# A change to a kernel

A Trainium2 kernel in Tile. Each change is traced through the code before it is run; then its result is given, and at the end why.

## The inputs

From the reference program:

~~~python
D_MODEL = 1024
BATCH = 1
SEQ = 1024
DEPTH = 2
DEC_BATCH = 1
DEC_SEQ = 32
PAST_LEN = 1024
CHUNK = 64
Q_BLOCK = 128
D_MIX = D_MODEL
A_HEADS = 8
A_HALF = 32
A_VDIM = 2 * A_HALF
B_HEADS = 4
B_DIM = 64
B_LEFT_CHUNKS = 8
B_REL_CLIP = 128
C_HEADS = 4
C_NOPE = 64
C_ROPE = 32
C_VDIM = 64
C_Q_LORA = 256
C_KV_LORA = 128
ROPE_THETA = 10000.0
T5_BUCKETS = 32
T5_MAX_DIST = 128
MEM_LEN = 256
M_HEADS = 4
M_DIM = 64
D_FF = 2816
CONV_W = 3
EPS = 1e-6
NEG = -1e30
N_MIX_PRE, N_MIX_POST, N_X_PRE, N_X_POST, N_F_PRE, N_F_POST, N_MEM = 0, 1, 2, 3, 4, 5, 6
N_NORMS = 7
IN_SIZES = (A_HEADS * 2 * A_HALF, A_HEADS * 2 * A_HALF, A_HEADS * A_VDIM,
            B_HEADS * B_DIM, B_HEADS * B_DIM, B_HEADS * B_DIM,
            C_Q_LORA, C_KV_LORA, C_ROPE)
IN_OFFSETS = tuple(int(v) for v in np.cumsum(IN_SIZES)[:-1])
D_IN = sum(IN_SIZES)
kernel_name = 'hybrid_chunk_stream_encoder_step'
~~~

The reference program's inputs, by name, type and shape:

~~~text
x_prompt: float32 [1, 1024, 1024]
x_sample: float32 [1, 32, 1024]
cache_a_k: float32 [2, 1, 1024, 8, 64]
cache_a_v: float32 [2, 1, 1024, 8, 64]
cache_b_k: float32 [2, 1, 512, 4, 64]
cache_b_v: float32 [2, 1, 512, 4, 64]
cache_c_latent: float32 [2, 1, 1024, 128]
cache_c_rope_k: float32 [2, 1, 1024, 32]
cache_mem_k: float32 [2, 1, 256, 4, 64]
cache_mem_v: float32 [2, 1, 256, 4, 64]
state_ffn_conv: float32 [2, 1, 2, 2816]
mem_prompt: float32 [1, 256, 1024]
w_in: float32 [2, 1024, 2720]
w_out: float32 [2, 1024, 1024]
norms: float32 [2, 7, 1024]
diff_lambda: float32 [2, 4, 32]
diff_subln: float32 [2, 64]
t5_bias: float32 [32, 8]
band_rel_bias: float32 [2, 4, 257]
mla_q_norm: float32 [2, 256]
mla_w_uq: float32 [2, 256, 384]
mla_kv_norm: float32 [2, 128]
mla_w_ukv: float32 [2, 128, 512]
w_xq: float32 [2, 1024, 256]
w_mk: float32 [2, 1024, 256]
w_mv: float32 [2, 1024, 256]
w_xo: float32 [2, 256, 1024]
w_gate: float32 [2, 1024, 2816]
w_up: float32 [2, 1024, 2816]
conv_w: float32 [2, 3, 2816]
conv_b: float32 [2, 2816]
w_down: float32 [2, 2816, 1024]
~~~

## The kernel

This version passes the check below. Parts that the changes do not touch are left out, as marked.

~~~python
import math
from collections import deque
from contextlib import ExitStack
import numpy as np
import concourse.bass as bass
import concourse.tile as tile
from concourse import mybir
F32 = mybir.dt.float32
F32R = mybir.dt.float32r
AF = mybir.ActivationFunctionType
ALU = mybir.AluOpType
AX = mybir.AxisListType
DEPTH, S, SD, T = 2, 1024, 32, 1056
KT = 8
FT = 22
MEM = 256
EPS = 1e-6
BIG = 1e30
CH = [(0, 352), (352, 352), (704, 352)]
W = 352
XC = [(i * 264, 264) for i in range(4)]
XW = 264
NQ = S // 128
C_NORM, C_SUB, C_QN, C_KVN, C_CONV, C_STATE = 0, 112, 114, 118, 120, 296
NCST = 384
class Enc:
    pipe = []
    def __init__(self, ctx, tc, io):
        self.tc, self.nc, self.io = tc, tc.nc, io
        self.n = 0
        self.sb = ctx.enter_context(tc.tile_pool(name="sb", bufs=1))
        self.pp = ctx.enter_context(tc.tile_pool(name="pp", bufs=1, space=bass.MemoryType.PSUM))
        self.dr = ctx.enter_context(tc.tile_pool(name="dr", bufs=1, space=bass.MemoryType.DRAM))
    BUFS = dict(X=16, V=4, op=4, vr=1, e0=2, e1=1, s=1, b=1, wr=2, wh=3, wl=3, zn=2, ob=2, st=2, qt=3, sm=8,
                strip=2, sst=1, qb=1, sg=1, kn=2, vn=3, sel=3)
    COLS = dict(X=T, V=T, op=T, vr=T + 2, e0=T + 2, e1=T + 2, s=2 * T, b=4 * T, wr=1024, wh=1024, wl=1024, zn=3 * W, ob=512, st=XW,
                qt=2 * XW, sm=8, strip=256, sst=160, qb=256, sg=256, kn=128, vn=256, sel=128)
    def t(self, tag, dt=F32):
        self.n += 1
        return self.sb.tile([128, self.COLS[tag]], dt, tag=tag, bufs=self.BUFS[tag], name=f"{tag}_{self.n}")
    def const(self, shape, name, dt=F32):
        return self.sb.tile(shape, dt, tag=name, bufs=1, name=name)
    PB = dict(g=2, sc=2, tr=2)
    def ps(self, tag):
        self.n += 1
        cols = 1024 if tag == "sc" else 512
        return self.pp.tile([128, cols], F32, tag=tag, bufs=self.PB[tag], name=f"ps_{tag}_{self.n}")
    def dram(self, shape, name, dt=F32):
        return self.dr.tile(shape, dt, tag=name, bufs=1, name=name)
    def dma(self, out, in_):
        return self.nc.sync.dma_start(out, in_)
    def dma_r(self, out, in_):
        return self.nc.gpsimd.dma_start(out, in_)
    def hi(self, eng, out, in_, scale=None):
        nc = self.nc
        if eng == "act":
            if scale is None:
                nc.scalar.activation(out, in_, AF.Copy)
            else:
                nc.scalar.activation(out, in_, AF.Copy, scale=scale)
        elif eng == "dve":
            if scale is None:
                nc.vector.tensor_copy(out, in_)
            else:
                nc.vector.tensor_scalar(out, in_, scale, None, op0=ALU.mult)
        else:
            nc.gpsimd.tensor_copy(out, in_)
    def lo(self, eng, out, in_, hi, scale=None):
        nc = self.nc
        h = hi.bitcast(F32)
        if scale is not None:
            nc.vector.scalar_tensor_tensor(out, in_, scale, h, op0=ALU.mult, op1=ALU.subtract)
        elif eng == "dve":
            nc.vector.tensor_sub(out, in_, h)
        else:
            nc.gpsimd.tensor_sub(out, in_, h)
    def weights(self, src, n=1024, eng="act", rows=128, dest=None):
        raw = self.t("wr")
        self.dma(raw[:rows, :n], src)
        h, lo = dest or (self.t("wh", F32R), self.t("wl", F32R))
        self.hi(eng, h[:rows, :n], raw[:rows, :n])
        self.lo("pool", lo[:rows, :n], raw[:rows, :n], h[:rows, :n])
        return h, lo
    def mm3(self, out, pairs):
        nc = self.nc
        n = len(pairs)
        for i, (wh, wl, xh, xl) in enumerate(pairs):
            nc.tensor.matmul(out, wh, xh, start=(i == 0), stop=False)
            nc.tensor.matmul(out, wh, xl, start=False, stop=False)
            nc.tensor.matmul(out, wl, xh, start=False, stop=(i == n - 1))
    def ln_exp_set(self):
        nc = self.nc
        return nc.scalar.add_instruction(mybir.InstLoadActFuncSet(name=nc.get_next_instruction_name(), act_func_set_id=6))
    def rstd(self, ps, d, r):
        nc = self.nc
        nc.scalar.activation(r, ps, AF.Ln, bias=self.eps, scale=1.0 / d)
        nc.scalar.activation(r, r, AF.Exp, scale=-0.5)
        return r
    def inv_rms(self, tiles, ones, d, w=W, work=None, r=None):
# ... lines 100 to 113 left out
    def setup(self):
        nc, io = self.nc, self.io
        self.cst = self.const([128, NCST], "cst")
        self.dma(self.cst, io["cst"])
        self.ones = self.const([128, 128], "ones")
        nc.vector.memset(self.ones, 1.0)
        self.small = self.const([128, 8], "small")
        self.eps = self.small[:, 0:1]
        nc.vector.memset(self.eps, EPS)
    def setup_attention(self):
        nc, io = self.nc, self.io
        self.ident = self.const([128, 128], "ident")
        self.dma(self.ident, io["ident"])
        self.bd = self.const([128, 128], "bd")
        self.dma(self.bd, io["bd"])
        self.nlam, self.sub = self.small[:, 1:3], self.small[:, 3:5]
        z = self.t("ob")
        lm = z[:, :256]
        src = io["lam"]
        self.dma(lm, bass.AP(tensor=src.tensor, offset=src.offset, ap=[[0, 128], [1, 256]]))
        l4 = lm.rearrange("p (l a b) -> p l a b", l=DEPTH, a=4)
        pr = z[:, 256:384].rearrange("p (l a b) -> p l a b", l=DEPTH, a=2)
        for a in range(2):
            nc.vector.tensor_mul(pr[:, :, a], l4[:, :, 2 * a], l4[:, :, 2 * a + 1])
        sm = self.t("sm")
        nc.vector.reduce_sum(sm[:, 0:4], pr.rearrange("p l a b -> p (l a) b"), axis=AX.X)
        nc.scalar.activation(sm[:, 0:4], sm[:, 0:4], AF.Exp)
        for l in range(DEPTH):
            li = 0.8 - 0.6 * math.exp(-0.3 * l)
            nc.vector.tensor_sub(self.nlam[:, l : l + 1], sm[:, 2 * l + 1 : 2 * l + 2], sm[:, 2 * l : 2 * l + 1])
            nc.vector.tensor_scalar(self.nlam[:, l : l + 1], self.nlam[:, l : l + 1], li, None, op0=ALU.subtract)
            nc.vector.tensor_scalar(self.sub[:, l : l + 1], self.cst[:, C_SUB + l : C_SUB + l + 1],
                                    1.0 - li, None, op0=ALU.mult)
        t5 = self.t("sm")
        self.dma(t5[:32, :8], io["t5"])
        dsel = self.t("ob")[:32, :384]
        self.dma(dsel, io["dsel"])
        p = self.ps("tr")[:8, :384]
        nc.tensor.matmul(p, t5[:32, :8], dsel, start=True, stop=True)
        va = self.t("ob")[:8, :384]
        nc.vector.tensor_copy(va, p)
        self.stripA = self.make_strip(va, 8, "sA")
    def strip_b(self, l):
        nc = self.nc
        tb, v = self.t("ob"), self.t("ob")[:4, :384]
        self.dma(tb[:4, :257], self.io["band"][l])
        nc.vector.memset(v, 0.0)
        nc.vector.tensor_scalar(v[:, 127:383], tb[:4, 0:256], tb[:4, 0:1], -1.0, op0=ALU.subtract, op1=ALU.mult)
        self.stripB = self.make_strip(v, 4, f"sB{l}")
    def make_strip(self, v, h, name):
        d = self.dram([h, 384], name + "v")
        self.dma(d[:, :], v)
        b = self.dram([h, 128, 384], name)
        s = d[:, :]
        self.dma(b[:, :, :], bass.AP(tensor=s.tensor, offset=s.offset, ap=[[384, h], [0, 128], [1, 384]]))
        return b
    def strip_ap(self, b, h, rows, n, nh=None):
        s = b[:, :, :]
        ap = [[383, rows], [1, n]]
        if nh:
            ap = [[128 * 384, nh]] + ap
        return bass.AP(tensor=s.tensor, offset=s.offset + h * 128 * 384 + 127, ap=ap)
    def strip(self, b, h):
        s = self.t("strip")
        self.dma(s, self.strip_ap(b, h, 128, 256))
        self.nc.gpsimd.memset(s[0:64, 192:256], BIG)
        return s
    def mem_setup(self):
        nc, io = self.nc, self.io
        raw = self.t("s")[:, : KT * MEM]
        self.dma(raw, io["mem"])
        mt = [raw[:, k * MEM : k * MEM + MEM] for k in range(KT)]
        w = self.t("e0")
        rs = self.inv_rms(mt, self.ones, 1024.0, MEM, [w[:, i * MEM : i * MEM + MEM] for i in range(4)])
        yield
        self.mk, self.mv = [], []
        for l in range(DEPTH):
            h = [self.t("V", F32R) for _ in range(2)]
            lo = [self.t("V", F32R) for _ in range(2)]
            mn = []
            for k in range(KT):
                g = self.gain(l, 6, k)
                x = self.t("st")[:, :MEM]
                nc.vector.scalar_tensor_tensor(x, mt[k], g, rs, op0=ALU.mult, op1=ALU.mult)
                sl = slice((k % 4) * MEM, (k % 4 + 1) * MEM)
                self.hi("act", h[k // 4][:, sl], x)
                self.lo("pool", lo[k // 4][:, sl], x, h[k // 4][:, sl])
                mn.append((h[k // 4][:, sl], lo[k // 4][:, sl]))
            dk = self.dram([128, 2, MEM], f"mk{l}")
            dv = self.dram([128, 2, MEM], f"mv{l}")
            for which, name in ((0, "w_mk"), (1, "w_mv")):
                for m in range(2):
                    wh, wl = self.weights(io[name][l, m])
                    p = self.ps("g")[:, :MEM]
                    self.mm3(p, [(wh[:, k * 128 : k * 128 + 128], wl[:, k * 128 : k * 128 + 128]) + mn[k]
                                 for k in range(KT)])
                    z = self.t("zn")
                    raw = z[:, :MEM]
                    nc.scalar.activation(raw, p, AF.Copy)
                    self.dma(io["o_mk" if which == 0 else "o_mv"][l, m], raw)
                    if which == 0:
                        self.dma(dk[:, m, :], raw)
                    else:
                        q = self.ps("tr")
                        for k in range(2):
                            nc.tensor.transpose(q[:, k * 128 : k * 128 + 128], raw[:, k * 128 : k * 128 + 128], self.ident)
                        tok = z[:, W : W + MEM]
                        nc.scalar.activation(tok, q[:, :MEM], AF.Copy)
                        self.dma(dv[:, :, m * 128 : m * 128 + 128], tok.rearrange("p (k c) -> p k c", k=2))
                    yield
            self.mk.append(dk)
            self.mv.append(dv)
    def gain(self, l, which, k):
        c = C_NORM + l * 56 + which * 8 + k
        return self.cst[:, c : c + 1]
    def prenorm(self, xs, l, which, xh, xl, lo=("pool",)):
        nc = self.nc
        r = self.inv_rms(xs, self.ones, 1024.0, XW)
        for k in range(KT):
            a = self.t("st")
            nc.vector.scalar_tensor_tensor(a, xs[k], self.gain(l, which, k), r, op0=ALU.mult, op1=ALU.mult)
            self.hi("act", xh[k], a)
            self.lo(lo[k % len(lo)], xl[k], a, xh[k])
    def prenorm_late(self, xs, l, which, xh, xl, r=None):
        nc = self.nc
        for k in range(KT):
            g = self.gain(l, which, k)
            nc.scalar.activation(xh[k], xs[k], AF.Identity, scale=g)
            nc.vector.scalar_tensor_tensor(xl[k], xs[k], g, xh[k].bitcast(F32), op0=ALU.mult, op1=ALU.subtract)
        return self.inv_rms(xs, self.ones, 1024.0, XW, r=r)
    def new_x(self):
        return [self.t("X", F32R) for _ in range(KT)], [self.t("X", F32R) for _ in range(KT)]
    def chunk_pages(self, tag="X"):
        if tag == "b":
            b = self.t("b", F32R)
            pages = [b[:, i * T : i * T + T] for i in range(4)]
        else:
            pages = [self.t("X", F32R) for _ in range(4)]
        aps = [[pages[2 * x + k // 4][:, (k % 4) * XW : (k % 4 + 1) * XW] for k in range(KT)] for x in range(2)]
        return aps[0], aps[1]
    def residual(self, src, cs):
        out = []
        for k in range(0, KT, 2):
            x = self.t("qt").rearrange("p (k c) -> p k c", k=2)
            self.dma(x, src[k : k + 2, :, cs].rearrange("k p c -> p k c"))
            out += [x[:, 0], x[:, 1]]
        return out
    def postnorm(self, ys, l, which, xs, out, store=None):
        nc = self.nc
        r = self.inv_rms(ys, self.ones, 1024.0, XW)
        for k in range(KT):
            nc.vector.scalar_tensor_tensor(ys[k], ys[k], self.gain(l, which, k), r, op0=ALU.mult, op1=ALU.mult)
            (nc.gpsimd if k % 2 else nc.vector).tensor_add(out[k], ys[k], xs[k])
            if store:
                self.dma(store(k), out[k])
    def z_tile(self, l, mt, evac, cols=128):
        wh, wl = self.weights(self.io["w_in"][l, mt])
        for c0, w in CH:
            cs = slice(c0, c0 + w)
            p = self.ps("g")[:cols, :w]
            self.mm3(p, [(wh[:, k * 128 : k * 128 + cols], wl[:, k * 128 : k * 128 + cols], self.Xh[k][:, cs], self.Xl[k][:, cs])
                         for k in range(KT)])
            evac(p, c0, cs)
            yield
    def store2(self, d, hl, cs):
        self.dma(d[:, :, cs].rearrange("x p c -> p x c").bitcast(F32), hl.bitcast(F32))
    def stack(self, d, hl, order, n, cs):
        for i, x in enumerate(order):
            self.dma(d[:, i, :, cs].bitcast(F32), hl[:, x].bitcast(F32))
    def z_q(self, l, mt, scale, d, n):
        def evac(p, c0, cs):
            z = self.t("zn", F32R).rearrange("p (x c) -> p x c", x=3)
            self.hi("act", z[:, 0], p, scale)
            self.lo("dve", z[:, 1], p, z[:, 0], scale)
            self.stack(d, z, (0, 1, 0) if n == 32 else (0, 1), n, cs)
        yield from self.z_tile(l, mt, evac)
    def out_cols(self, dst, raw, c0, first):
        a = max(first, c0)
        if a < c0 + W:
            self.dma(dst[:, a - first : c0 + W - first], raw[:, a - c0 : W])
    def z_k(self, l, mt, dst, first, d, n):
        nc = self.nc
        def evac(p, c0, cs):
            z = self.t("zn", F32R).rearrange("p (x c) -> p x c", x=3)
            raw = z[:, 2].bitcast(F32)
            nc.scalar.activation(raw, p, AF.Copy)
            self.out_cols(dst, raw, c0, first)
            self.hi("dve", z[:, 0], raw)
            self.lo("pool", z[:, 1], raw, z[:, 0])
            self.stack(d, z, (0, 0, 1), n, cs)
        yield from self.z_tile(l, mt, evac)
    def z_v(self, l, mt, dst, first, vn, pages):
        nc = self.nc
        raw = self.t("vr")[:, :T]
        def evac(p, c0, cs):
            nc.scalar.activation(raw[:, cs], p, AF.Copy)
        yield from self.z_tile(l, mt, evac)
        self.dma(dst, raw[:, first:T])
        q = self.ps("tr")
        nc.tensor.transpose(q[:32, :128], raw[:, S:T], self.ident)
        q3 = q[:32, :128].rearrange("p (h d) -> p h d", h=2)
        nc.scalar.activation(vn, q3, AF.Copy)
        for j in range(2):
            v = self.t("V", F32R)[:, :1024].rearrange("p (k h c) -> p k h c", k=4, h=2)
# ... lines 318 to 321 left out
            q4 = q.rearrange("p (k h d) -> p k h d", k=4, h=2)
            self.hi("act", v[:, :, :, 0:64], q4)
            self.lo("dve", v[:, :, :, 64:128], q4, v[:, :, :, 0:64])
            pages.append(v)
        yield
    def transposes(self, e, kts, e0):
        out = []
        for g in range(0, len(kts), 4):
            q = self.ps("tr")
            for i, (kt, s) in enumerate(kts[g : g + 4]):
                c = (kt - e0) * 128
                self.nc.tensor.transpose(q[:, i * 128 : i * 128 + 128], e[:, c : c + 128], self.ident)
            out.append(q)
        return out
    def split_banks(self, banks, kts, aT, half):
        for q, g in zip(banks, range(0, len(kts), 4)):
            s0, n = kts[g][1], len(kts[g : g + 4])
            q3 = q[:, : n * 128].rearrange("p (k c) -> p k c", k=n)
            oh = aT[:, 0, s0 : s0 + n, half * 128 : half * 128 + 128]
            ol = aT[:, 1, s0 : s0 + n, half * 128 : half * 128 + 128]
            self.hi("act", oh, q3)
            self.lo("dve", ol, q3, oh)
    def push(self, stages):
        self.pipe.append([0, stages])
        self.step()
    def step(self):
        todo = []
        for u in self.pipe:
            todo += [(place, f) for age, place, f in u[1] if age == u[0]]
            u[0] += 1
        self.pipe = [u for u in self.pipe if any(age >= u[0] for age, _, _ in u[1])]
        for _, f in sorted(todo, key=lambda x: x[0]):
            f()
    def flush(self):
        while self.pipe:
            self.step()
    def finish_unit(self, t, e, P, box, kts, slots, k0, spans, v, tag, out):
        banks = []
        def turn():
            banks.extend(self.transposes(e(), kts, k0))
        def split():
            if t % 2 == 0:
                box.append(self.aT_tile(slots))
            self.split_banks(banks, kts, box[0], t % 2)
        def product():
            a = self.pv_sum(self.pv(v, box[0], spans, tag), slice(0, 64))
            self.dma(out, a)
        return turn, split, product
    def aT_tile(self, n):
        k = 4 if n <= 4 else 8
        a = self.t("s" if n <= 4 else "b", F32R)
        return a[:, : 512 * k].rearrange("p (x k c) -> p x k c", x=2, k=k)
    PORDER = (2, 0, 3, 1)
    def pv(self, v, aT, spans, tag="tr"):
        nc = self.nc
        p = self.ps(tag)[:, :256]
        n = len(spans)
        for i, (kt, s, a, b) in enumerate(spans):
            nc.tensor.matmul(p[:, a:b], v(kt), aT[:, 0, s, a:b], start=(i == 0), stop=False)
            nc.tensor.matmul(p[:, a:b], v(kt), aT[:, 1, s, a:b], start=False, stop=(i == n - 1))
        return p
    def pv_sum(self, p, rows):
        nc = self.nc
        z = self.t("ob")
        tmp = z[0:64, 0:256]
        a = z[rows, 256:512]
        nc.scalar.activation(tmp, p[64:128, :256], AF.Copy)
        nc.vector.tensor_add(a, p[0:64, :256], tmp)
        return a
    def o_split(self, p, hpos, oh, ol, cs):
        r = slice(64 * hpos, 64 * hpos + 64)
        a = self.pv_sum(p, r)
        self.hi("act", oh[r, cs], a)
        self.lo("pool", ol[r, cs], a, oh[r, cs])
    def softmax_tail(self, sc, n, m, e, z):
        self.nc.scalar.activation(e[:, :n], sc, AF.Exp, bias=m, scale=-1.0, accum_out=z)
    def attn_a(self, l, p, qd, kd, pages, od):
        nc = self.nc
        for h2 in range(2):
            h = 2 * p + h2
            head = {}
            for P in self.PORDER:
                box, tiles = [], {}
                spans = [(k, k, 0, 256) for k in range(2 * P + 1)] + [(2 * P + 1, 2 * P + 1, 128, 256)]
                def load(P=P, tiles=tiles, h=h, h2=h2, head=head):
                    if not head:
                        head["strip"] = self.strip(self.stripA, h)
                        for c in range(2):
                            k = head[c] = self.t("op", F32R)
                            self.dma_r(k[:96, :S], kd[2 * h2 + c, :, :, :S].rearrange("x d c -> (x d) c"))
                    qt = tiles["q"] = self.t("qt", F32R)[:, :512].rearrange("p (c q) -> p c q", c=2)
                    self.dma_r(qt[:96], qd[2 * h2 : 2 * h2 + 2, :, :, P * 256 : P * 256 + 256].rearrange("c x d q -> (x d) c q"))
                for t in (2 * P, 2 * P + 1):
# ... lines 415 to 417 left out
                    for cs in ((1, 0),) if n <= 512 else ((1,), (0,)):
# ... lines 419 to 440 left out
                        def weights(n=n, cs=cs, w=w):
                            sm, sc = w["sm"], w.pop("sc")
                            for c in cs:
                                e = w[c] = self.t("e%d" % c)
                                self.softmax_tail(sc[c], n, sm[:, c : c + 1], e, sm[:, 2 + c : 3 + c])
                                nc.vector.reciprocal(sm[:, 2 + c : 3 + c], sm[:, 2 + c : 3 + c])
                                if c:
                                    nc.gpsimd.tensor_scalar(e[:, :n], e[:, :n], sm[:, 3:4], self.nlam[:, l : l + 1],
                                                            op0=ALU.mult, op1=ALU.mult)
                        def combine(n=n, w=w):
                            nc.vector.scalar_tensor_tensor(w[0][:, :n], w[0][:, :n], w["sm"][:, 2:3], w[1][:, :n],
                                                           op0=ALU.mult, op1=ALU.add)
                        stages = [(2, 5, scores), (3, 1, weights)]
                        if t % 2 == 0 and 1 in cs:
                            stages.append((0, 6, load))
                        if 0 in cs:
                            turn, split, product = self.finish_unit(
# ... lines 458 to 461 left out
                            if t % 2:
                                stages.append((6, 4, product))
                        self.push(stages)
                        yield
    def attn_one(self, t, n, k0, get, qkmm, mask, finish, load):
# ... lines 467 to 484 left out
        def weights():
            sm = w["sm"]
            self.e_tags.rotate(-1)
            e = w["e"] = self.t(self.e_tags[0])
            self.softmax_tail(w.pop("sc"), n, sm[:, 0:1], e, sm[:, 1:2])
            nc.vector.reciprocal(sm[:, 1:2], sm[:, 1:2])
            nc.gpsimd.tensor_scalar(e[:, :n], e[:, :n], sm[:, 1:2], 1.0, op0=ALU.mult, op1=ALU.mult)
        turn, split, product = finish(lambda: w["e"])
        stages = [(2, 5, scores), (3, 1, weights), (self.TURN, 0, turn), (self.TURN, 3, split)]
        if t % 2 == 0:
            stages.append((0, 6, load))
        else:
            stages.append((self.TURN + 1, 4, product))
        self.push(stages)
    TURN = 5
    def attn_b(self, l, p, qd, kd, pages, od):
        nc = self.nc
        for h2 in range(2):
            h = 2 * p + h2
            head = {}
            for P in self.PORDER:
                base = max(0, 2 * P - 4)
                tiles, box = {}, []
                def load(P=P, tiles=tiles, h=h, h2=h2, head=head):
                    if not head:
                        head["strip"] = self.strip(self.stripB, h)
                        kh, kl = head["k"] = [self.t("op", F32R) for _ in range(2)]
                        self.dma_r(kh[:, :S], kd[h2, 0:2, :, :S].rearrange("x d c -> (x d) c"))
                        self.dma_r(kl[:64, :S], kd[h2, 2, :, :S])
                    q = tiles["q"] = self.t("qt", F32R)
                    self.dma_r(q[:, :256], qd[h2, :, :, P * 256 : P * 256 + 256].rearrange("x d c -> (x d) c"))
                lo2 = max(0, 2 * P - 3)
                spans = [(k, k - base, 0, 256) for k in range(lo2, 2 * P + 1)]
                if lo2 > base:
                    spans.append((base, 0, 0, 128))
                spans.append((2 * P + 1, 2 * P + 1 - base, 128, 256))
                for t in (2 * P, 2 * P + 1):
                    def qkmm(out, a, b, t=t, tiles=tiles, head=head):
                        kh, kl = head["k"]
                        qs = tiles["q"][:, (t % 2) * 128 : (t % 2) * 128 + 128]
                        nc.tensor.matmul(out, qs, kh[:, a:b], start=True, stop=False)
                        nc.tensor.matmul(out, qs[:64], kl[:64, a:b], start=False, stop=True)
                    def mask(sc, n, t=t):
                        if t >= 4:
                            nc.vector.memset(sc[64:128, 0:64], BIG)
                    k0 = max(0, t - 4)
                    def finish(e, t=t, P=P, box=box, k0=k0, base=base, spans=spans, h2=h2):
                        return self.finish_unit(
                            t, e, P, box, [(k, k - base) for k in range(k0, t + 1)], 2 * P + 2 - base, k0, spans,
                            lambda kt: pages[kt // 4][:, kt % 4, h2, :], "g",
                            od[64 * h2 : 64 * h2 + 64, P * 256 : P * 256 + 256])
# ... lines 536 to 540 left out
        def mask(sc, n):
            nc.vector.memset(sc[0:64, n - 64 : n], BIG)
        for P in self.PORDER:
            tiles, box = {}, []
            def load(P=P, tiles=tiles):
                if not head:
                    k = head["k"] = [self.t("op", F32R) for _ in range(2)]
                    for r in range(2):
                        self.dma_r(k[r][:96, :S], kd[r, h, :, :S])
                q = tiles["q"] = self.t("qt", F32R)[:, :512].rearrange("p (x q) -> p x q", x=2)
                self.dma_r(q[:96], qd[:, h, :, P * 256 : P * 256 + 256].rearrange("x d c -> d x c"))
            spans = [(kt, kt, 0, 256) for kt in range(2 * P + 1)] + [(2 * P + 1, 2 * P + 1, 128, 256)]
            for t in (2 * P, 2 * P + 1):
                def qkmm(out, a, b, t=t, tiles=tiles):
                    q, k = tiles["q"], head["k"]
                    qs = slice((t % 2) * 128, (t % 2) * 128 + 128)
                    nc.tensor.matmul(out, q[:96, 0, qs], k[0][:96, a:b], start=True, stop=False)
                    nc.tensor.matmul(out, q[:96, 0, qs], k[1][:96, a:b], start=False, stop=False)
                    nc.tensor.matmul(out, q[:96, 1, qs], k[0][:96, a:b], start=False, stop=True)
                def finish(e, t=t, P=P, box=box, spans=spans):
                    return self.finish_unit(
                        t, e, P, box, [(k, k) for k in range(t + 1)], 2 * P + 2, 0, spans,
                        lambda kt: pages[kt // 2][:, kt % 2, h, :], "g",
                        od[64 * (h % 2) : 64 * (h % 2) + 64, P * 256 : P * 256 + 256])
                self.attn_one(t, (t + 1) * 128, 0, lambda: head, qkmm, mask, finish, load)
                yield
    def sample_soft(self, Sg, n, pair=None):
        nc = self.nc
        sm = self.t("sm")
        nc.vector.tensor_reduce(sm[:, 0:1], Sg[:, :n], axis=AX.X, op=ALU.min)
        nc.scalar.activation(Sg[:, :n], Sg[:, :n], AF.Exp, bias=sm[:, 0:1], scale=-1.0, accum_out=sm[:, 1:2])
        nc.vector.reciprocal(sm[:, 1:2], sm[:, 1:2])
        d = self.t("sel")
        if pair is None:
            nc.vector.tensor_scalar(d, self.ident, sm[:, 1:2], None, op0=ALU.mult)
            return d
        nc.vector.tensor_scalar(d[0:64, :64], self.ident[0:64, 0:64], sm[0:64, 1:2], None, op0=ALU.mult)
        nc.vector.tensor_scalar(d[64:128, :64], self.ident[64:128, 64:128], sm[64:128, 1:2], pair[64:128],
                                op0=ALU.mult, op1=ALU.mult)
        return d[:, :64]
    def sample_scores(self, Sg, w, mms, c0, strip, n):
        nc = self.nc
        p = self.ps("g")[:, :w]
        for i, (a, b) in enumerate(mms):
            nc.tensor.matmul(p, a, b, start=(i == 0), stop=(i == len(mms) - 1))
        b0 = n - 160 if strip is not None else n
        cut = min(max(b0 - c0, 0), w)
        if cut > 0:
            nc.scalar.activation(Sg[:, c0 : c0 + cut], p[:, :cut], AF.Copy)
        if cut < w:
            s0 = c0 + cut - b0
            nc.vector.tensor_add(Sg[:, c0 + cut : c0 + w], p[:, cut:w], strip[:, s0 : s0 + w - cut])
# ... lines 593 to 611 left out
    def sample_pv(self, parts, nh):
        nc = self.nc
        p = self.ps("tr")
        for i, (a, v) in enumerate(parts):
            for h in range(nh):
                hs = slice(h * 32, h * 32 + 32)
                nc.tensor.matmul(p[0:64, hs], v(h), a[:, hs], start=(i + h == 0), stop=(i == len(parts) - 1 and h == nh - 1))
        p4 = p[0:64, : nh * 32].rearrange("p (m h q) -> p m h q", h=2, q=32)
        o = self.t("sel")[:, : nh * 16].rearrange("p (m q) -> p m q", q=32)
        nc.scalar.activation(o[0:64], p4[:, :, 0], AF.Copy)
        nc.vector.tensor_copy(o[64:128], p4[:, :, 1])
        return o
    def raw(self, src, rows=128, n=1024, tag="wl"):
        t = self.t(tag)[:rows, :n]
        self.dma(t, src)
        return t
    def sample_a(self, l, p, qd, kd, vn, od):
        nc, io = self.nc, self.io
        k = self.raw(io["cak"][l, p])
        qb = self.t("qb")[:, :128]
# ... lines 632 to 635 left out
        sst = self.t("sst")
# ... lines 637 to 659 left out
        yield
    def qb_heads(self, hi, lo):
        qb = self.t("qb")[:, :256].rearrange("p (m c) -> p m c", m=2)
        self.nc.gpsimd.memset(qb, 0.0)
        for h in range(4):
            r = slice(64 * (h % 2), 64 * (h % 2) + 64)
            self.nc.gpsimd.tensor_add(qb[r, h // 2, 32 * h : 32 * h + 32], hi(h // 2)[r], lo(h // 2)[r])
        return qb
# ... lines 668 to 675 left out
        sst = self.t("sst")
        self.dma(sst, self.strip_ap(self.stripB, 0, 32, 160, nh=4))
        yield
        qb = self.qb_heads(lambda m: sg[:, 0, m, 0], lambda m: sg[:, 0, m, 1])
# ... lines 680 to 707 left out
        qb = self.qb_heads(lambda m: sg[:, m, 0], lambda m: sg[:, m, 1])
# ... lines 709 to 752 left out
    def z_cq(self, l, cq):
        nc = self.nc
        for m in range(2):
            def evac(p, c0, cs, m=m):
                raw = self.t("zn")[:, :W]
                nc.scalar.activation(raw, p, AF.Copy)
                self.dma(cq[m, :, cs], raw)
            yield from self.z_tile(l, 18 + m, evac)
    def z_ckv(self, l, lat, kcd):
        nc, io = self.nc, self.io
        def evac_kv(p, c0, cs):
            z = self.t("zn")
            w = [z[:, i * W : i * W + W] for i in range(3)]
            raw = w[0]
            nc.scalar.activation(raw, p, AF.Copy)
            r = self.inv_rms([raw], self.ones, 128.0, work=w[1:])
            nc.vector.scalar_tensor_tensor(raw, raw, self.cst[:, C_KVN + l : C_KVN + l + 1], r, op0=ALU.mult, op1=ALU.mult)
            self.dma(io["o_lat"][l, :, cs], raw)
            self.dma(lat[:, cs], raw)
# ... lines 772 to 786 left out
        yield from self.z_tile(l, 21, evac_pe, cols=64)
    def c_prep(self, l, lat, kcd, out):
        nc, io = self.nc, self.io
        raw = self.t("X")
# ... lines 791 to 810 left out
        wh, wl = self.weights(io["w_uq"][l])
        qd = self.dram([2, 4, 96, T], f"cqd{l}", F32R)
        scale = -(96.0 ** -0.5)
        def load(c0, w):
            cs = slice(c0, c0 + w)
            rt = self.t("X")[:, :W]
            self.dma(rt, io["rope"][:, cs])
            xp = self.t("X")[:, :T].rearrange("p (x c) -> p x c", x=3)
            self.dma(xp[:, 0:2], cq[:, :, cs].rearrange("m p c -> p m c"))
            return [xp[:, m] for m in range(2)], rt
# ... lines 821 to 867 left out
    def proj_chunk(self, ws, xs, c0, w, evac, tags=("g",)):
        cs = slice(c0, c0 + w)
        for m in range(KT):
            ms = slice(m * 128, m * 128 + 128)
            p = self.ps(tags[m % len(tags)])[:, :w]
            self.mm3(p, [(wh[:, ms], wl[:, ms], xh[:, cs], xl[:, cs]) for (wh, wl), (xh, xl) in zip(ws, xs)])
            evac(m, p)
    def accumulate(self, y, first, cs):
        nc = self.nc
        def evac(m, p):
            if first:
                nc.scalar.activation(y[m][:, cs], p, AF.Copy)
            else:
                nc.vector.tensor_add(y[m][:, cs], y[m][:, cs], p)
        return evac
    def proj_group(self, wsrc, xs, y, first, chunks=CH, tags=("g", "tr")):
        ws = [self.weights(s) for s in wsrc]
        for c0, w in chunks:
            self.proj_chunk(ws, xs, c0, w, self.accumulate(y, first, slice(c0, c0 + w)), tags)
    def new_y(self):
        return [self.t("V" if m < 4 else "op") for m in range(KT)]
    @staticmethod
    def seq(*gens):
        for g in gens:
            yield from g
    @staticmethod
    def both(*gens):
        live = list(gens)
        while live:
            for g in list(live):
                try:
                    next(g)
                except StopIteration:
                    live.remove(g)
                else:
                    yield
    @staticmethod
    def merge(main, n, fill, steps, rest=False):
        done = 0
        for i, _ in enumerate(main):
            while done < (i + 1) * steps // n:
                next(fill, None)
                done += 1
        if rest:
            for _ in fill:
                pass
    def mix(self, l):
# ... lines 915 to 920 left out
        def a_qk(p):
            yield from self.z_q(l, 3 * p, sa, zA[p][0], 32)
            yield from self.z_k(l, 3 * p + 1, io["o_ak"][l, p], 0, zA[p][1], 32)
        def a_v(p):
            yield from self.z_v(l, 3 * p + 2, io["o_av"][l, p], 0, vnA[32 * p : 32 * p + 32, 0:2], zA[p][2])
        def b_qk(p):
            yield from self.z_q(l, 12 + 3 * p, sb_, zB[p][0], 64)
            yield from self.z_k(l, 13 + 3 * p, io["o_bk"][l, p], 512, zB[p][1], 64)
        def b_v(p):
            yield from self.z_v(l, 14 + 3 * p, io["o_bv"][l, p], 512, vnB[0:32, 2 * p : 2 * p + 2], zB[p][2])
        def attn_a(p):
            qd, kd, pages = zA[p]
            return self.attn_a(l, p, qd, kd, pages, od[p])
        def sample_a(p):
            qd, kd, _ = zA[p]
            yield from self.sample_a(l, p, qd, kd, vnA[32 * p : 32 * p + 32, 0:2], od[p])
        O = {}
        def outputs(p, tag="X"):
# ... lines 939 to 943 left out
            for c0, w in CH:
                cs = slice(c0, c0 + w)
                if p < 4:
                    r = self.inv_rms([a[:, cs]], self.bd, 64.0)
                    nc.vector.scalar_tensor_tensor(a[:, cs], a[:, cs], self.sub[:, l : l + 1], r, op0=ALU.mult, op1=ALU.mult)
                self.hi("act", oh[:, cs], a[:, cs])
                self.lo("pool", ol[:, cs], a[:, cs], oh[:, cs])
                yield
        cp, cqs = [], []
        cq = self.dram([2, 128, T], f"cq{l}")
        lat = self.dram([128, T], f"lat{l}")
        kcd = self.dram([2, 4, 96, T], f"kc{l}", F32R)
        first = [self.z_q(l, 0, sa, zA[0][0], 32), self.z_k(l, 1, io["o_ak"][l, 0], 0, zA[0][1], 32), a_v(0)]
        self.pending(first)
        for z in first:
            for _ in z:
                pass
        def attn_b(g):
            return self.attn_b(l, g, zB[g][0], zB[g][1], zB[g][2], od[4 + g])
# ... lines 963 to 979 left out
        def attn_c():
            for h in range(4):
                yield from self.attn_c(l, h, qd, kcd, pages, od[6 + h // 2])
# ... lines 983 to 989 left out
        for _ in outputs(5, "e0"):
# ... lines 991 to 997 left out
    def cross(self, l, y, O):
        nc, io = self.nc, self.io
        scale = -(64.0 ** -0.5)
        wo = [self.weights(io["w_out"][l, k]) for k in (6, 7)]
        page = self.t("s", F32R)
# ... lines 1003 to 1008 left out
        vr = vr.rearrange("p (k h c) -> p k h c", k=2, h=4)
        self.hi("act", v[:, :, :, 0:64], vr)
        self.lo("pool", v[:, :, :, 64:128], vr, v[:, :, :, 0:64])
        xn, q, Ox, F = {}, [], [], {}
        def cols(c):
            return slice(c * XW, c * XW + XW)
        def chunk(c):
            return [t[:, cols(c)] for t in y]
        def a_mm(c):
            self.proj_chunk(wo, O, c * XW, XW, self.accumulate(y, False, cols(c)))
        def a_post(c):
            ys = chunk(c)
            self.postnorm(ys, l, 1, self.residual(self.xcur, cols(c)), ys)
        def a_pre(c):
            xh, xl = self.chunk_pages()
            xn[c] = (xh, xl, self.prenorm_late(chunk(c), l, 2, xh, xl))
        def b(c):
            if not q:
                q.extend(([self.t("X", F32R) for _ in range(2)], [self.t("X", F32R) for _ in range(2)]))
            xh, xl, r = xn.pop(c)
            for m in range(2):
                wh, wl = wq[m]
                p = self.ps("g")[:, :XW]
                self.mm3(p, [(wh[:, k * 128 : k * 128 + 128], wl[:, k * 128 : k * 128 + 128], xh[k], xl[k]) for k in range(KT)])
                a = self.t("st")
                nc.vector.scalar_tensor_tensor(a, p, scale, r, op0=ALU.mult, op1=ALU.mult)
                self.hi("act", q[0][m][:, cols(c)], a)
                self.lo("pool", q[1][m][:, cols(c)], a, q[0][m][:, cols(c)])
        def c_att(P):
            if not Ox:
# ... lines 1039 to 1041 left out
            for t in (2 * P, 2 * P + 1):
# ... lines 1043 to 1054 left out
                for h in range(4):
                    hs = slice(h * 256, h * 256 + 256)
                    nc.scalar.activation(e[:, hs], sc[:, hs], AF.Exp, bias=sm[:, h : h + 1], scale=-1.0,
                                         accum_out=sm[:, 4 + h : 5 + h])
                nc.vector.reciprocal(sm[:, 4:8], sm[:, 4:8])
                for h in range(4):
                    hs = slice(h * 256, h * 256 + 256)
                    nc.gpsimd.tensor_scalar(e[:, hs], e[:, hs], sm[:, 4 + h : 5 + h], 1.0, op0=ALU.mult, op1=ALU.mult)
                yield
                kts = [(i, i) for i in range(8)]
# ... lines 1065 to 1073 left out
        def d_mm(c):
            if not y2:
                y2["w"] = [self.weights(io["w_xo"][l, k]) for k in range(2)]
            s = self.t("s").rearrange("p (k c) -> p k c", k=KT)
            y2[c] = [s[:, k] for k in range(KT)]
            def evac(m, p):
                nc.scalar.activation(y2[c][m], p, AF.Copy)
            self.proj_chunk(y2["w"], [(Ox[0][m], Ox[1][m]) for m in range(2)], c * XW, XW, evac)
        x2 = self.dram([KT, 128, T], f"x2_{l}")
        def d_post(c):
            ys = chunk(c)
            self.postnorm(y2.pop(c), l, 3, ys, ys, lambda k: x2[k, :, cols(c)])
        def d_pre(c):
            if not F:
                F["r"] = self.t("zn")
            F[c] = self.chunk_pages("b" if c == 3 else "X")
            self.prenorm_late(chunk(c), l, 4, *F[c], r=F["r"][:, cols(c)])
        def run(*steps):
            for f, c in steps:
                f(c)
                yield
        def weave(g, h):
            live = [g, h]
            while live:
                for x in list(live):
                    if next(x, self) is self:
                        live.remove(x)
        for _ in run((a_mm, 0), (a_mm, 1), (a_post, 0), (a_pre, 0), (a_mm, 2), (a_post, 1), (b, 0), (a_pre, 1)):
# ... lines 1102 to 1107 left out
    def sample_x(self, l, qh, ql, Oh, Ol):
# ... lines 1109 to 1111 left out
        qb = self.qb_heads(*[lambda m, q=q: q[m][:, S:T].bitcast(F32) for q in (qh, ql)])
# ... lines 1113 to 1117 left out
        aT, _ = self.sample_pt(Sg, 2, d, 128, new=False, tag="ob")
        yield
        o = self.sample_pv([(aT[i], lambda h, i=i: v[:, i * 256 + h * 64 : i * 256 + h * 64 + 64]) for i in range(2)], 4)
        for m in range(2):
            self.hi("act", Oh[m][:, S:T], o[:, m])
            self.lo("pool", Ol[m][:, S:T], o[:, m], Oh[m][:, S:T])
    def ffn(self, l, F, xres, d_mm, d_post, d_pre):
        nc, io = self.nc, self.io
        G = 2
# ... lines 1127 to 1130 left out
        def conv_col(f, j):
            c = C_CONV + (l * FT + f) * 4 + j
            return self.cst[:, c : c + 1]
        def unit(w, c, p):
            wh, wl = w
            xh, xl = F[c]
            self.mm3(p, [(wh[:, k * 128 : k * 128 + 128], wl[:, k * 128 : k * 128 + 128], xh[k], xl[k]) for k in range(KT)])
# ... lines 1138 to 1152 left out
        def conv(f):
# ... lines 1154 to 1157 left out
            for a, b, o in ((0, S, 0), (S, T, 2)):
                nc.scalar.activation(cv[:, a:b], gp[:, a + o : b + o], AF.Identity, bias=conv_col(f, 3), scale=conv_col(f, 2))
            for tap in (1, 0):
                d = 2 - tap
                for a, b, o in ((d, S, 0), (S, T, 2)):
                    nc.vector.scalar_tensor_tensor(cv[:, a:b], gp[:, a + o - d : b + o - d], conv_col(f, tap), cv[:, a:b],
                                                   op0=ALU.mult, op1=ALU.add)
            silu = nc.scalar.activation(cv, cv, AF.Silu)
            if f == FT - 1:
# ... lines 1167 to 1170 left out
        def up_unit(f, c):
            if c == 0:
                wts["u", f] = self.weights(io["w_up"][l, f])
            if c % 2 == 0:
                up[f, c // 2] = self.ps("sc")
            unit(wts["u", f], c, up[f, c // 2][:, (c % 2) * 512 :][:, :XW])
        def hidden(f):
# ... lines 1178 to 1185 left out
            for c in range(2):
                p = up[f, c].rearrange("p (b c) -> p b c", b=2)[:, :, :XW]
                nc.vector.tensor_mul(cv[:, c], cv[:, c], p)
            self.hi("act", hh, gate[f])
            self.lo("pool", hl, gate[f], hh)
            hs[f] = (hh, hl)
        y = None
        def down(g):
            nonlocal y
            if g == 0:
                y = self.new_y()
            self.proj_group([io["w_down"][l, f] for f in range(g * G, g * G + G)],
                            [hs[f] for f in range(g * G, g * G + G)], y, g == 0)
        def seq(*steps):
            for f, a in steps:
                f(*a)
# ... lines 1202 to 1213 left out
                for c in range(4):
                    up_unit(f, c)
            hidden(f)
        ws = [self.weights(io["w_down"][l, f]) for f in range(FT - G, FT)]
        if not last:
            self.Xh, self.Xl = self.new_x()
        def mm(c):
            cs = slice(c * XW, c * XW + XW)
            self.proj_chunk(ws, [hs[f] for f in range(FT - G, FT)], c * XW, XW, self.accumulate(y, False, cs), ("g", "tr"))
        def post(c):
            cs = slice(c * XW, c * XW + XW)
            ys = [t[:, cs] for t in y]
            self.postnorm(ys, l, 5, self.residual(xres, cs), ys, lambda k: x3[k, :, cs])
            if not last:
                self.prenorm(ys, l + 1, 0, [t[:, cs] for t in self.Xh], [t[:, cs] for t in self.Xl])
        seq((mm, (0,)), (mm, (1,)), (post, (0,)), (mm, (2,)), (post, (1,)), (mm, (3,)), (post, (2,)))
        self.xcur = x3
        def pending(first=()):
            for i in range(2):
                for z in first:
                    next(z)
            post(3)
            self.dma(io["o_conv"][l], convo)
        self.pending = pending
    def run(self):
        nc, io = self.nc, self.io
        self.ln_exp_set()
        self.setup()
        self.xcur = io["x"]
        self.Xh, self.Xl = self.new_x()
        xb = self.t("b").rearrange("p (k c) -> p k c", k=4)
        xs = [xb[:, k] for k in range(4)] + [self.t("op") for _ in range(4)]
        def load(c):
            cs = slice(c * XW, c * XW + XW)
            self.dma(xb[:, :, cs], io["x"][0:4, :, cs].rearrange("k p c -> p k c"))
            for k in range(4, KT):
                self.dma(xs[k][:, cs], io["x"][k, :, cs])
        def norm(c):
            cs = slice(c * XW, c * XW + XW)
            self.prenorm([x[:, cs] for x in xs], 0, 0, [t[:, cs] for t in self.Xh], [t[:, cs] for t in self.Xl], ("pool", "dve"))
        for c in range(4):
            load(c)
        norm(0)
        norm(1)
        def pending(first):
            for z in first:
                next(z)
            norm(2)
            self.setup_attention()
            for z in first:
                next(z)
            norm(3)
            mem = self.mem_setup()
            next(mem)
            for z in first:
                next(z)
                for _ in range(2):
                    next(mem)
            for _ in mem:
                pass
        self.pending = pending
        for l in range(DEPTH):
            self.cross(l, *self.mix(l))
        self.pending()
def body(tc, io):
    with ExitStack() as ctx:
        Enc(ctx, tc, io).run()
def _bucket(rel):
    n = np.abs(rel)
    nf = np.maximum(n, 1).astype(np.float32)
    large = 8 + (np.log(nf / np.float32(8)) / np.float32(math.log(16)) * np.float32(8)).astype(np.int32)
    large = np.minimum(large, 15)
    return np.where(rel > 0, 16, 0) + np.where(n < 8, n, large)
def _inputs(i):
    f = np.float32
    i = {k: np.asarray(v) for k, v in i.items()}
    L = DEPTH
    def cols(w):
        n = w.shape[2] // 128
        return w.reshape(L, KT, 128, n, 128).transpose(0, 3, 2, 1, 4).reshape(L, n, 128, 1024)
    a = {}
    x = np.concatenate([i["x_prompt"][0], i["x_sample"][0]], axis=0)
    a["x"] = x.T.reshape(KT, 128, T)
    a["mem"] = i["mem_prompt"][0].T.reshape(KT, 128, MEM).transpose(1, 0, 2).reshape(128, KT * MEM)
    wi = i["w_in"]
    tiles = []
    for p in range(4):
        tiles += [wi[:, :, p * 128 : p * 128 + 128], wi[:, :, 512 + p * 128 : 640 + p * 128],
                  wi[:, :, 1024 + p * 128 : 1152 + p * 128]]
    for p in range(2):
        tiles += [wi[:, :, 1536 + p * 128 : 1664 + p * 128], wi[:, :, 1792 + p * 128 : 1920 + p * 128],
                  wi[:, :, 2048 + p * 128 : 2176 + p * 128]]
    tiles += [wi[:, :, 2304:2432], wi[:, :, 2432:2560], wi[:, :, 2560:2688]]
    pe = wi[:, :, 2688:2720]
    sw = np.concatenate([pe[:, :, 16:], pe[:, :, :16]], axis=2)
    tiles += [np.concatenate([pe, sw, pe, sw], axis=2)]
    a["w_in"] = cols(np.concatenate(tiles, axis=2))
    a["w_out"] = i["w_out"].reshape(L, KT, 128, 1024)
    a["w_xo"] = i["w_xo"].reshape(L, 2, 128, 1024)
    a["w_down"] = i["w_down"].reshape(L, FT, 128, 1024)
    for n in ("w_xq", "w_mk", "w_mv", "w_gate", "w_up"):
        a[n] = cols(i[n])
    uq = i["mla_w_uq"].reshape(L, 2, 128, 4, 96)
# ... lines 1317 to 1329 left out
    a["ckpe"] = i["cache_c_rope_k"][:, 0].transpose(0, 2, 1)
    a["cmk"] = i["cache_mem_k"][:, 0].reshape(L, MEM, 2, 128).transpose(0, 3, 2, 1).reshape(L, 128, 512)
    a["cmv"] = i["cache_mem_v"][:, 0].reshape(L, 2, 128, 256).transpose(0, 2, 1, 3).reshape(L, 128, 512)
    c = np.zeros((128, NCST), f)
# ... lines 1334 to 1357 left out
_OUTS = {
# ... lines 1359 to 1364 left out
    "o_pe": (DEPTH, 32, T),
    "o_mk": (DEPTH, 2, 128, MEM),
    "o_mv": (DEPTH, 2, 128, MEM),
    "o_conv": (DEPTH, 128, FT, 4),
}
def _outputs(r):
    L = DEPTH
    def tok(a, lo, hi, *shape):
        b = a.reshape(L, -1, a.shape[-1])[:, :, lo:hi].transpose(0, 2, 1)
        return np.ascontiguousarray(b.reshape((L, 1, hi - lo) + shape))
    y = r["o_y"].reshape(1024, T).T
    conv = r["o_conv"].transpose(0, 3, 2, 1).reshape(L, 1, 4, FT * 128)
    A, B, M = (8, 64), (4, 64), (4, 64)
    return (
# ... lines 1379 to 1381 left out
        tok(r["o_lat"], 0, S, 128), tok(r["o_pe"], 0, S, 32),
        tok(r["o_mk"], 0, MEM, *M), tok(r["o_mv"], 0, MEM, *M),
        np.ascontiguousarray(conv[:, :, 0:2]),
        tok(r["o_ak"], S, T, *A), tok(r["o_av"], S, T, *A),
# ... lines 1386 to 1389 left out
def _build(nc, arrays):
    io = {}
    for k, v in arrays.items():
        io[k] = nc.dram_tensor("i_" + k, v.shape, F32, kind="ExternalInput").ap()
    for k, s in _OUTS.items():
        io[k] = nc.dram_tensor(k, s, F32, kind="ExternalOutput").ap()
    with tile.TileContext(nc) as tc:
        body(tc, io)
def kernel(**inputs):
    import concourse.bacc as _bacc
    from concourse.bass_utils import run_bass_kernel_spmd as _run
    arrays = _inputs(inputs)
    nc = _bacc.Bacc("TRN2", target_bir_lowering=False, num_devices=1)
    _build(nc, arrays)
    r = _run(nc, [{"i_" + k: v for k, v in arrays.items()}], core_ids=[0])
    return _outputs(r.results[0])
~~~

## The check

Each version is built for the chip and then run in the instruction-level simulator with its race detector on. The run must end, and the outputs must be finite and agree with the reference within bounds. A version can fail by a data race, a semaphore race, a deadlock, NaN or inf, wrong values, a read of memory that it has not written, or a refusal by the build. The simulator fills memory that was never written with NaN and refuses most reads of bytes that still belong to an earlier tile. Tile gives a tile its slot at its first write; tiles of one tag take their slots in the order in which the code first writes them, while other ready work may be reordered; a deadlock over slots is found when the kernel is built.

## Change 1, to the kernel above

~~~diff
--- before.py
+++ after.py
@@ -193,12 +193,12 @@
             mn = []
             for k in range(KT):
                 g = self.gain(l, 6, k)
-                x = self.t("st")[:, :MEM]
-                nc.vector.scalar_tensor_tensor(x, mt[k], g, rs, op0=ALU.mult, op1=ALU.mult)
                 sl = slice((k % 4) * MEM, (k % 4 + 1) * MEM)
-                self.hi("act", h[k // 4][:, sl], x)
-                self.lo("pool", lo[k // 4][:, sl], x, h[k // 4][:, sl])
-                mn.append((h[k // 4][:, sl], lo[k // 4][:, sl]))
+                a, b = h[k // 4][:, sl], lo[k // 4][:, sl]
+                nc.scalar.activation(a, mt[k], AF.Identity, scale=g)
+                nc.vector.scalar_tensor_tensor(b, mt[k], g, a.bitcast(F32), op0=ALU.mult, op1=ALU.subtract)
+                mn.append((a, b))
+            yield
             dk = self.dram([128, 2, MEM], f"mk{l}")
             dv = self.dram([128, 2, MEM], f"mv{l}")
             for which, name in ((0, "w_mk"), (1, "w_mv")):
@@ -209,7 +209,7 @@
                                  for k in range(KT)])
                     z = self.t("zn")
                     raw = z[:, :MEM]
-                    nc.scalar.activation(raw, p, AF.Copy)
+                    nc.vector.tensor_mul(raw, p, rs)
                     self.dma(io["o_mk" if which == 0 else "o_mv"][l, m], raw)
                     if which == 0:
                         self.dma(dk[:, m, :], raw)
@@ -1256,19 +1256,22 @@
         norm(0)
         norm(1)
         def pending(first):
+            mem = self.mem_setup()
+            next(first[0])
+            norm(2)
+            next(first[1])
+            self.setup_attention()
+            next(mem)
+            next(first[2])
+            next(mem)
+            next(first[0])
+            norm(3)
+            next(first[1])
+            next(mem)
+            next(first[2])
             for z in first:
+                next(mem)
                 next(z)
-            norm(2)
-            self.setup_attention()
-            for z in first:
-                next(z)
-            norm(3)
-            mem = self.mem_setup()
-            next(mem)
-            for z in first:
-                next(z)
-                for _ in range(2):
-                    next(mem)
             for _ in mem:
                 pass
         self.pending = pending
~~~

### Trace

1. The hunks, in order.
- Hunk 1 (`mem_setup`, k loop): the `st` tile `x` goes. ScalarE writes `a` = `h[k//4][:, sl]` (tag `V`, F32R, [128, 256]) from `mt[k]` (tag `s`) scaled by `g`. VectorE writes `b` = `lo[k//4][:, sl]`. `rs` is no longer applied here. One `yield` is added per layer.
- Hunk 2: `raw` (tag `zn`) is written by VectorE as `p * rs`, with `p` in PSUM tag `g` and `rs` in an `e0` tile.
- Hunk 3 (`pending` in `run`): `mem_setup` is advanced earlier, interleaved with `first[0..2]`, `norm(2)`, `norm(3)` and `setup_attention`. The interleaved steps touch, among others, tags `V` (bufs 4), `vr`, `s`, `e0`, `zn`, `wr`, `wh`, `wl`, `st`, `ob`, `sm`, `g`, `tr`, and `Xh`/`Xl`.

The bodies of `inv_rms`, part of `mix` and four lines of the `z_v` j loop are left out.

2. Arithmetic of hunks 1 and 2. Before, the result was W^T(mt·g·rs), with `rs` of shape [128, MEM], one value per token column, formed with `self.ones` and so equal on all partitions. After, it is (W^T(mt·g))·rs. `p` is [128, 256] with tokens on the columns, so the column scale commutes with the matmul. `a` holds the rounded mt·g and `b` the remainder, so the split is intact.

3. Operands. `g` is a [128,1] fp32 column of `cst`, a legal pointer scale for ScalarE. `scalar_tensor_tensor(b, mt[k], g, a.bitcast(F32), ...)` has two SBUF inputs, both starting at partition 0. `tensor_mul(raw, p, rs)` has one PSUM input; the Trainium skill, page "PSUM — Partial Sum Buffer", allows VectorE at most one tensor input from PSUM. All three are legal.

4. Lifetime of `rs`. It now lives until the last evacuation of layer 1. It is made with the work list cut from `w = self.t("e0")`, bufs 2. The printed code takes no other `e0` tile inside `pending`; `z_q`, `z_k`, `z_v` and `prenorm` use `zn`, `vr`, `st`. No slot is contested here.

5. Step counts. `mem` yields: Y0 after `inv_rms`; per layer one after the split and four after the products, 11 in all. Each `z_tile` yields after each of the 3 chunks of `CH`. Code order in the new `pending`:
- f0 chunk 0, norm(2), f1 chunk 0, setup_attention, mem→Y0, f2 chunk 0
- mem→split of layer 0 (writes `h[0]`, `lo[0]`, `h[1]`, `lo[1]`)
- f0 chunk 1, norm(3), f1 chunk 1, mem→(l0, mk, m0), f2 chunk 1
- loop: mem→(l0, mk, m1), f0 chunk 2; mem→(l0, mv, m0), f1 chunk 2; mem→(l0, mv, m1), f2 chunk 2
- `for _ in mem`: split of layer 1 and its four products.

That is 6 explicit calls on `mem` and 3 on each of `first`; none raises StopIteration.

6. Are `Xh`/`Xl` columns written before they are read? Chunk 0 reads columns 0..352; norm(0) and norm(1) cover 0..528. Chunk 1 reads 352..704; norm(2) extends to 792 and is traced before the first chunk-1 step. Chunk 2 reads 704..1056; norm(3) extends to 1056 and precedes the loop. Every read is covered.

7. `self.ident` is set in `setup_attention`, which comes before the first `next(mem)`; the transposes in (l0, mv, m0) find it. `self.eps` and `self.ones` come from `setup`.

8. Tag `V`, 4 slots. Layer 0's split takes all four at the second `next(mem)`. `z_v` takes its `V` tiles only after `yield from self.z_tile` is exhausted. The third `next(first[2])` stops at the yield after chunk 2, so those tiles come in `mix`'s `for _ in z`, after `mem` is drained. Layer 1's four tiles wait for the layer 0 products, which are traced earlier. The question left is whether those products can get their other slots.

9. Tags `wh` and `wl`, bufs 3 each. `z_tile` calls `self.weights(...)` once, before `for c0, w in CH`, and every chunk's `mm3` reads `wh` and `wl`. Order of first writes:
- tile 1: f0 (`w_in` 0), last read in f0 chunk 2
- tile 2: f1 (`w_in` 1), last read in f1 chunk 2
- tile 3: f2 (`w_in` 2), last read in f2 chunk 2
- tile 4: (l0, mk, m0), at the third `next(mem)`
- tile 5: (mk, m1); tile 6: (mv, m0); tile 7: (mv, m1).

Tile 4 is written while tiles 1 to 3 all have readers traced later. In the passing order the first `next(z)` of the last loop finishes f0 chunk 2 before any memory weight is loaded, so a slot was free. Now tile 4 must wait for f0 chunk 2 or another later reader. Since other ready work may be reordered, this is a deadlock only if those readers depend on tile 4.

10. Does f0 chunk 2 depend on tile 4? Order of first writes in tag `g` (2 slots), after f1 chunk 1: `p` of (mk, m0), f2 chunk 1, (mk, m1), f0 chunk 2, (mv, m0), f1 chunk 2, (mv, m1), f2 chunk 2. Tiles of one tag are first written in code order. The `g` tile of (mk, m0) is first written by `nc.tensor.matmul(out, wh, xh, start=(i == 0), ...)`, which reads `wh` tile 4. The `g` tiles of f2 chunk 1, f0 chunk 2, f1 chunk 2 and f2 chunk 2 all come after it in that tag, so none of their matmuls can start before it.

11. The cycle. `self.hi(eng, h[:rows, :n], ...)` for tile 4 needs a free `wh` slot. Slot 1 frees after f0 chunk 2, slot 2 after f1 chunk 2, slot 3 after f2 chunk 2. Each of those writes a `g` tile that stands behind (mk, m0)'s, and that one needs tile 4. No slot can be released. Tag `zn` repeats the pattern: the `z` of (mk, m0) precedes the `z` of f0 chunk 2's evac, and it is written from `p`. Tag `wl` is held the same way. The unprinted lines can add `wh` or `g` tiles but cannot free these three.

12. Remaining places. `s` (bufs 1): `raw` is loaded at Y0 and held to layer 1's split, with no other printed `s` tile in between. `tr`: `setup_attention`'s tile is copied out at once, and the `q` tiles of the mv steps are each evacuated in their step. `ob` (bufs 2) and `sm` in `setup_attention` keep their order. No tag grows, so SBUF and PSUM totals are unchanged. Fewer `st` tiles are taken, and the waits removed with `x` are replaced by the read of `a` in the `b` instruction, which Tile tracks.

13. Weighing. The arithmetic, operands and column coverage hold. The one fault is the fourth `wh`/`wl` tile, requested between f1 chunk 1 and f2 chunk 1 while three tiles are live whose last readers sit behind it in the `g` order. This holds on every schedule and is met at build time, before any value is computed. The version is expected to fail with a deadlock over slots.

Verdict before the run: it deadlocks (chance of passing: 5 in 100).

### Result

The version deadlocked.

~~~text
DeadlockException: Deadlock detected!
Tile qb_1001_5742 (needed by I-5743, InstMemset from kernel.py::632) is waiting for a slot of tag 'qb' of pool 'sb' (bufs=1); all of that tag's slots are held by qb_927_5433.
Tile wh_97_592 (needed by I-594, InstActivation from kernel.py::58) is waiting for a slot of tag 'wh' of pool 'sb' (bufs=3); all of that tag's slots are held by wh_45_242, wh_60_331, wh_75_422.
Tile V_124_854 (needed by I-858, InstActivation from kernel.py::198) is waiting for a slot of tag 'V' of pool 'sb' (bufs=4); all of that tag's slots are held by V_78_452, V_79_453, V_80_454, V_81_455.
Tile wr_109_717 (needed by I-718, InstDMACopy from kernel.py::51) is waiting for a slot of tag 'wr' of pool 'sb' (bufs=2); all of that tag's slots are held by wr_102_651, wr_96_590.
Tile strip_320_1984 (needed by I-1985, InstDMACopy from kernel.py::51) is waiting for a slot of tag 'strip' of pool 'sb' (bufs=2); all of that tag's slots are held by strip_157_1053, strip_232_1489.
Tile sst_1003_5749 (needed by I-5750, InstDMACopy from kernel.py::51) is waiting for a slot of tag 'sst' of pool 'sb' (bufs=1); all of that tag's slots are held by sst_929_5440.
If the tiles on a line above must be live at the same time, raise bufs= for their tag or give some of them another tag.
  line 1406, in kernel: _build(nc, arrays)
  line 1399, in _build: with tile.TileContext(nc) as tc:
~~~

## Trying a fix

Steps 9 to 11 found this: the waiting `wh_97` is tile 4, and its holders `wh_45`, `wh_60` and `wh_75` are tiles 1 to 3. The third `next(mem)`, and the loop's order, are the fault: f0 chunk 2 must be traced before any memory weight.

~~~diff
--- before.py
+++ after.py
@@ -1268,9 +1268,8 @@
             norm(3)
             next(first[1])
-            next(mem)
             next(first[2])
             for z in first:
+                next(z)
                 next(mem)
-                next(z)
             for _ in mem:
                 pass
~~~

f0 chunk 2 now stands before the first memory product in tags `g` and `zn`, so it can release a `wh` and a `wl` slot for tile 4. Later memory weights can reuse that slot. Five explicit calls on `mem` remain and the drain makes the other six. No `bufs` count grows. The remaining risk is a second fault around `rs` in `e0` or the unprinted work tile of norm(3), but neither tag appears in the message. Chance of passing: 89 in 100.

The patched version passed the check.

The run confirms that the reordered `pending` builds and passes in the simulator; the patched version was not run on a chip. The patch cures the fault and gives up memory products between chunks 1 and 2, one more moving to the drain. "f0 chunk 2 must be traced before any memory weight" is too strong: a finished `first[1]`, or a `first[2]` not yet begun, also leaves a slot. The forecast's "neither tag appears" guesses at the left-out body of `inv_rms`.

## Why change 1 failed

Steps 9 to 11 and the first try have the cause right. The deciding rule comes from the description of the check: tiles of one tag are first written in code order. A tile that waits for a slot therefore also blocks the later tiles of any tag in which its consumer writes first, here `g`. The original order protected these lines by finishing `first[0]` before it loaded a memory weight.

On a chip. The build stops while the instructions are being ordered, so no program exists and nothing reaches a chip.

The trace in hindsight. Steps 9 to 11 decided it. The message confirms the waiting `wh` tile and its three holders; the order in tag `g` is read from the code. The recount for change 1 gives 11 yields, 6 explicit calls on `mem` and 3 on each of `first`; the patched version makes 5 calls on `mem`.

Step 8's doubt is settled: `V_124_854` waits only as a consequence, and the patched version keeps the same four-tile split. Step 11's claim on `wl` is not named in the message and was not run separately. Steps 2 and 4 rested on the left-out body of `inv_rms`; the patched version keeps hunks 1 and 2 and passes, which bears them out for this check, though no run tested either hunk alone.

To carry over. When generator steps are interleaved anew, count for each tag the tiles whose last reader comes later in the code, and compare with `bufs` at each new allocation. If the tag is full, check whether each holder has a later reader that depends on the new tile, through data or because it first writes a tile of another tag, such as a PSUM tile, behind the consumer of the new tile. Where no manual order, barrier, pool boundary or control-flow block fixes the order, one holder whose later reads and writes are all free of this, and can get their other slots, is enough to release a slot.
